# A change to a kernel

A Trainium2 kernel in Tile. Each change is traced through the code before it is run; then its result is given, and at the end why.

## The inputs

From the reference program:

~~~python
D_MODEL = 1024
BATCH = 1
SEQ = 256
DEPTH = 2
HEAD_DIM = 64
RET_HEADS = 4
FOX_HEADS = 4
RWKV_HEADS = 4
RET_W = RET_HEADS * HEAD_DIM
FOX_W = FOX_HEADS * HEAD_DIM
RWKV_W = RWKV_HEADS * HEAD_DIM
RET_CHUNK = 128
FOX_BLOCK = 128
ROPE_BASE = 10000.0
DECAY_LORA = 64
AAA_LORA = 64
GATE_LORA = 128
N_BRANCH = 3
D_FF = -(-(8 * D_MODEL) // (3 * 256)) * 256
NORM_EPS = 1e-6
RET_GN_EPS = 1e-5
RWKV_GN_EPS = 64e-5
RET_COLS = 4 * RET_W
FOX_COLS = 3 * FOX_W + FOX_HEADS
RWKV_COLS = 3 * RWKV_W + DECAY_LORA + AAA_LORA + GATE_LORA
GATE_COLS = N_BRANCH * D_MODEL
IN_COLS = RET_COLS + FOX_COLS + RWKV_COLS + GATE_COLS
kernel_name = "hybrid_retention_fox_rwkv7_gated_block"
_drawn_inputs = setup_inputs
def setup_inputs(seed: int = 0) -> dict:
    key = jax.random.key(seed)
    ks = jax.random.split(key, 32)
    f32 = jnp.float32
    nrm = lambda k, shape, s: (jax.random.normal(k, shape, f32) * s)
    L, D = DEPTH, D_MODEL
    return {
        "x": nrm(ks[0], (BATCH, SEQ, D), 1.0),
        "mix_norm": 1.0 + nrm(ks[1], (L, D), 0.02),
        "w_in": nrm(ks[2], (L, D, IN_COLS), D ** -0.5),
        "ret_gn": 1.0 + nrm(ks[3], (L, RET_W), 0.02),
        "fox_q_norm": 1.0 + nrm(ks[4], (L, HEAD_DIM), 0.02),
        "fox_k_norm": 1.0 + nrm(ks[5], (L, HEAD_DIM), 0.02),
        "fox_f_bias": 2.0 + nrm(ks[6], (L, FOX_HEADS), 0.5),
        "rwkv_mu": jax.random.uniform(ks[7], (L, RWKV_COLS), f32),
        "rwkv_w0": nrm(ks[8], (L, RWKV_W), 0.5),
        "rwkv_w2": nrm(ks[9], (L, DECAY_LORA, RWKV_W), 0.1),
        "rwkv_a0": nrm(ks[10], (L, RWKV_W), 0.1),
        "rwkv_a2": nrm(ks[11], (L, AAA_LORA, RWKV_W), 0.1),
        "rwkv_g2": nrm(ks[12], (L, GATE_LORA, RWKV_W), GATE_LORA ** -0.5),
        "rwkv_k_k": 0.85 + nrm(ks[13], (L, RWKV_W), 0.02),
        "rwkv_k_a": 1.0 + nrm(ks[14], (L, RWKV_W), 0.02),
        "rwkv_r_k": nrm(ks[15], (L, RWKV_W), 0.1),
        "rwkv_gn": 1.0 + nrm(ks[16], (L, RWKV_W), 0.02),
        "p_ret": nrm(ks[17], (L, RET_W, D), RET_W ** -0.5),
        "p_fox": nrm(ks[18], (L, FOX_W, D), FOX_W ** -0.5),
        "p_rwkv": nrm(ks[19], (L, RWKV_W, D), RWKV_W ** -0.5),
        "w_out": nrm(ks[20], (L, D, D), D ** -0.5),
        "ffn_norm": 1.0 + nrm(ks[21], (L, D), 0.02),
        "w_gate_up": nrm(ks[22], (L, D, 2 * D_FF), D ** -0.5),
        "w_down": nrm(ks[23], (L, D_FF, D), D_FF ** -0.5),
    }
def setup_inputs(seed=0):
    import zlib
    import numpy as np
    out = dict(_drawn_inputs(seed))
    spreads = {}
    factors = {'ret_gn': 6.434,
     'fox_q_norm': 8.0,
     'fox_k_norm': 8.0,
     'rwkv_k_k': 64.0,
     'rwkv_k_a': 5.611,
     'rwkv_gn': 6.255,
     'ffn_norm': 4.565}
    for name, (base, spread) in spreads.items():
        noise = np.random.default_rng([zlib.crc32(name.encode()), seed]).standard_normal(out[name].shape)
        drawn = base * np.exp(spread * noise) if base else spread * noise
        out[name] = __import__('jax').numpy.asarray(drawn.astype(out[name].dtype))
    for name, factor in factors.items():
        out[name] = (out[name] * factor).astype(out[name].dtype)
    return out
~~~

## The kernel

This version passes the check below. Parts that the changes do not touch are left out, as marked.

~~~python
from contextlib import ExitStack
import numpy as np
import concourse.bass as bass
import concourse.tile as tile
from concourse import mybir
F32 = mybir.dt.float32
F32R = mybir.dt.float32r
AF = mybir.ActivationFunctionType
ALU = mybir.AluOpType
AX = mybir.AxisListType
P = 128
T = 256
DM = 1024
KT = DM // P
DEPTH = 2
HD = 64
DFF = 2816
FT = DFF // P
C = 64
NC = T // C
B = 32
# ... lines 22 to 27 stand in the diff
    d = {}
    d["ident"] = np.eye(P, dtype=f)
    d["bones"] = (p[:, None] // HD == p[None, :] // HD).astype(f)
    d["sel"] = (p[:, None] // HD == np.arange(2)[None, :]).astype(f)
    t = np.arange(T)
    d["tri"] = np.stack([(p[:, None] + P * s) <= t[None, :] for s in range(2)], 1).astype(f)
    half = HD // 2
    inv = (10000.0 ** (-np.arange(half, dtype=f) / half)).astype(f)
    ang = (t.astype(f)[None, :] * inv[p % half][:, None]).astype(f)
    d["cos"] = np.cos(ang).astype(f)
    d["sin"] = (np.sin(ang) * np.where(p % HD < half, -1.0, 1.0)[:, None]).astype(f)
    lg = np.log1p(-np.exp2(-5.0 - np.arange(4, dtype=np.float64)))
    dist = t[None, None, :] - p[:, None, None]
    m = np.where(dist >= 0, np.exp(lg[None, :, None] * np.maximum(dist, 0)), 0.0) * HD ** -0.5
    d["retmask"] = m.astype(f)
# ... lines 43 to 45 left out
    d["smask"] = np.broadcast_to((np.arange(2 * T) % C != 0).astype(f), (P, 2 * T))
    s = p % C
    tt = np.arange(C)
    d["gmask"] = np.concatenate([s[:, None] <= tt[None, :], s[:, None] < tt[None, :]], 1).astype(f)
    d["nmask"] = ((s[:, None] // Q % 2 == 0) & (tt[None, :] // Q == s[:, None] // Q + 1)).astype(f)
    cols = [1e-6, 1e-6 * 0.5, 1e-5 * 0.5, 64e-5 * 0.5, 1.0, 10 * np.log(2.0), 0.0]
    d["cc"] = np.broadcast_to(np.array(cols, f)[None, :], (P, len(cols)))
# ... lines 53 to 75 left out
def pack_inputs(inp, depth=DEPTH):
# ... lines 77 to 83 left out
    for l in range(depth):
        fb = np.broadcast_to(f["fox_f_bias"][l][None, :], (P, 4))
# ... lines 86 to 127 left out
class Kernel:
    def __init__(self, ctx, tc, d, depth=DEPTH, debug=None):
# ... lines 130 to 134 left out
        self.raw = e(tc.tile_pool(name="raw", bufs=2))
        self.spl = e(tc.tile_pool(name="spl", bufs=4))
        self.xp = e(tc.tile_pool(name="xp", bufs=4))
        self.ps = e(tc.tile_pool(name="ps", bufs=4, space=bass.MemoryType.PSUM))
# ... lines 139 to 142 left out
        pz = self.ps.tile([P, T], F32, tag="fr", bufs=1, name="pz")
# ... lines 144 to 149 left out
        w0 = self.raw.tile([P, 2080], F32, tag="raw", name=self.nm("raw"))
# ... lines 151 to 178 left out
    def nm(self, s):
        self.uid += 1
        return f"{s}_{self.uid}"
    def blocks(self, src, n, width=P, per=8):
        raw = self.raw.tile([P, 2080], F32, tag="raw", name=self.nm("raw"))
# ... lines 184 to 188 left out
    def piece(self, raw, s, m, width=P):
        nc = self.nc
        r = raw[:, s * width:(s + m) * width]
        hi = self.spl.tile([P, 1040], F32R, tag="whi", name=self.nm("whi"))
# ... lines 193 to 202 left out
    def gemm_pair(self, src, xs, w=None, tag="mm"):
        ps = self.ps.tile([P, 2, T], F32, tag=tag, bufs=4 if tag == "mm" else 2, name=self.nm("mm"))
# ... lines 205 to 213 left out
    def rsqrt(self, pool, tag, ss, scale, eps_half, shape, bufs=None):
# ... lines 215 to 218 left out
        nc.vector.tensor_scalar(out=z, in0=ss, scalar1=0.5 * scale, scalar2=eps_half, op0=ALU.mult, op1=ALU.add)
# ... lines 220 to 223 left out
        nc.vector.scalar_tensor_tensor(out=y, in0=u, scalar=1.5, in1=y, op0=ALU.add, op1=ALU.mult)
# ... lines 225 to 237 left out
    def norm(self, l, gname, raw=None):
# ... lines 239 to 254 left out
    def rstd(self, acc, natural):
        nc = self.nc
        for j in range(4):
# ... lines 258 to 260 left out
            else:
                sq = self.xp.tile([P, 2, T], F32, tag="sq", bufs=1, name=self.nm("sq"))
                nc.scalar.activation(sq, x, AF.Square)
                nc.vector.tensor_tensor(out=acc, in0=acc, in1=sq, op=ALU.add)
        tot = self.xp.tile([P, T], F32, tag="tot", bufs=1, name=self.nm("tot"))
        nc.vector.tensor_tensor(out=tot, in0=acc[:, 0, :], in1=acc[:, 1, :], op=ALU.add)
        pss = self.ps.tile([P, T], F32, tag="fr", bufs=1, name=self.nm("pss"))
# ... lines 268 to 284 left out
    def gemm_v(self, src, width, xs):
        ps = [self.ps.tile([P, width], F32, tag="mm", name=self.nm("mv")) for _ in range(2)]
        w = self.blocks(src, KT, width=width, per=4)
        for k in range(KT):
            for t in range(2):
                self.mm3n(ps[t], xs[k], w[k], slice(t * P, (t + 1) * P), k == 0, k == KT - 1)
        return ps
    def b2(self, ap):
        return ap.unsqueeze(1).broadcast_to([P, 2, T])
    def layer(self, l):
        tc, nc, d = self.tc, self.nc, self.d
        xs, acc, w = self.norm(l, "mixg", None if l else self.w0)
        with ExitStack() as st:
            e = st.enter_context
            self.big = e(tc.tile_pool(name="big", bufs=1))
            self.t2 = e(tc.tile_pool(name="t2", bufs=13))
            self.sm = e(tc.tile_pool(name="sm", bufs=1))
# ... lines 302 to 308 stand in the diff
                        nc.tensor.transpose(ps[:, i, t * P:(t + 1) * P], self.merged[0, j // 2, t][:, o:o + P], self.c["ident"])
                hi, lo = self.split(self.t2, ps, [P, 2, T], ("t2", "t2"), scale=0.5)
                mx += [(hi[:, i, :], lo[:, i, :]) for i in range(2)]
            for j in range(4):
                ps = self.gemm_pair(d["wo"][l, j], mx)
                x = self.xp.tile([P, 2, T], F32, tag="x", bufs=5, name=self.nm("x"))
                nc.vector.tensor_tensor(out=x, in0=self.xt[j], in1=ps, op=ALU.add)
                self.xt[j] = x
        self.ffn(l)
    def mixers(self, l, xs, acc, w):
        self.y = [None] * 3
        self.merged = []
        self.need = None
        ps = self.gemm_pair(self.d["win"][l, 0], xs, w, tag="rw")
        rstd, rn = self.rstd(acc, True)
        rw = self.rwkv_in(l, xs, rstd, ps)
        clock = {"gemm": 0.0, "rwkv": 0.0}
        run = {"gemm": self.gemms(l, xs, rstd, rn), "rwkv": self.rwkv(l, rw)}
        self.start = []
        def step(n):
            try:
                clock[n] += next(run[n])
            except StopIteration:
                del run[n], clock[n]
            for m, g in self.start:
                run[m], clock[m] = g, clock["gemm"]
            self.start = []
        while run:
            n = min(clock, key=clock.get)
            if n == "gemm" and self.need is not None and self.need in run:
                n = self.need
            step(n)
    def gemms(self, l, xs, rstd, rn):
        nc, d = self.nc, self.d
# ... lines 343 to 355 stand in the diff
        for b in (0, 1, 2):
            for c in range(2):
                ps = [self.ps.tile([P, 512], F32, tag="mm", name=self.nm("mg")) for _ in range(2)]
                for k0 in (0, 4):
                    w = self.blocks(d["wgate"][l, b, c, :, k0 * 512:(k0 + 4) * 512], 4, width=512, per=2)
# ... lines 361 to 367 stand in the diff
                    gates[b, c, t] = g
            if b == 0:
# ... lines 370 to 376 stand in the diff
                for c in range(2):
                    for t in range(2):
                        ps = self.ps.tile([P, 512], F32, tag="mm", name=self.nm("pp"))
                        for k in range(2):
                            self.mm3n(ps, (y[0][:, k, :], y[1][:, k, :]), w[2 * c + k], slice(t * P, (t + 1) * P), k == 0, k == 1)
                        g = gates[bb, c, t]
# ... lines 383 to 390 stand in the diff
        xs, acc, _ = self.norm(l, "ffng")
        hs = []
        with ExitStack() as st:
            e = st.enter_context
            hp = e(tc.tile_pool(name="hp", bufs=1))
            ft = e(tc.tile_pool(name="ft", bufs=3))
            for j in range(FT // 2):
                pg = self.gemm_pair(d["wg"][l, j, 0], xs)
                if j == 0:
                    rstd, _ = self.rstd(acc, False)
                pu = self.gemm_pair(d["wg"][l, j, 1], xs)
                t = ft.tile([P, 2, T], F32, tag="t", name=self.nm("t"))
                nc.vector.tensor_tensor(out=t, in0=pg, in1=self.b2(rstd), op=ALU.mult)
                nc.scalar.activation(t, t, AF.Silu)
# ... lines 405 to 408 left out
            for j in range(4):
# ... lines 410 to 413 left out
                nc.gpsimd.tensor_tensor(out=x, in0=self.xt[j], in1=t, op=ALU.add)
                self.xt[j] = x
    def t512(self, name, dt=F32):
        return self.t2.tile([P, 2, T], dt, tag="t2", name=self.nm(name))
    def rwkv_in(self, l, xs, rstd, ps):
        nc = self.nc
        rav = self.big.tile([P, 2 * NC, 3 * C], F32, tag="q6", bufs=1, name=self.nm("rav"))
# ... lines 421 to 425 left out
        def mix(j, pj, dd):
            for i in range(2):
                nc.vector.scalar_tensor_tensor(out=dst[j][:, i, :], in0=dd[:, i, :], scalar=self.prm(l, "mu", 2 * j + i),
                                               in1=pj[:, i, 1:], op0=ALU.mult, op1=ALU.add)
        last = None
        for j in range(4):
            if j:
                ps = self.gemm_pair(self.d["win"][l, j], xs, tag="rw" if j == 1 else "mm")
            pj = self.big.tile([P, 2, T + 1], F32, tag="pj", bufs=2, name=self.nm("pj"))
# ... lines 435 to 444 left out
    def ch(ap):
        return ap.rearrange("p a (c t) -> p (a c) t", t=C)
    def rwkv(self, l, rw):
        nc, c = self.nc, self.c
        r, k, v, wg, rav = rw
        big, sm = self.big, self.sm
        pt = lambda n: self.ps.tile([P, 2, T], F32, tag="rw", bufs=2, name=self.nm(n))
        ch = self.ch
        fl = lambda t: t.rearrange("p a t -> p (a t)")
        xw = sm.tile([P, T], F32, name="xw")
        nc.scalar.activation(xw[:64, :], wg[0:64, 0, :], AF.Tanh)
        sg = sm.tile([P, T], F32, name="sg")
        nc.scalar.activation(sg, wg[:, 1, :], AF.Tanh, scale=0.5)
        nc.vector.tensor_scalar(out=sg, in0=sg, scalar1=0.5, scalar2=0.5, op0=ALU.mult, op1=ALU.add)
# ... lines 459 to 464 stand in the diff
            nc.tensor.matmul(pa[:, i, :], w2a2[64:128, i * P:(i + 1) * P], wg[64:128, 0, :], start=True, stop=True)
        hb = sm.tile([P, 12], F32, name="hb")
        nc.gpsimd.tensor_scalar(out=hb[:, 0:4], in0=self.prm(l, "w0", 0, 4), scalar1=0.5, scalar2=None, op0=ALU.mult)
        nc.gpsimd.tensor_scalar(out=hb[:, 4:6], in0=self.prm(l, "ka", 0, 2), scalar1=0.5, scalar2=None, op0=ALU.mult)
        nc.gpsimd.tensor_scalar(out=hb[:, 6:8], in0=self.prm(l, "ka", 0, 2), scalar1=-0.5, scalar2=1.0, op0=ALU.mult, op1=ALU.add)
        tw, ta = self.t512("tw"), self.t512("ta")
        for i in range(2):
            nc.scalar.activation(tw[:, i, :], pw[:, i, :], AF.Tanh, scale=0.5, bias=hb[:, i:i + 1])
            nc.scalar.activation(ta[:, i, :], pa[:, i, :], AF.Tanh, scale=0.5, bias=hb[:, 2 + i:3 + i])
        pg = pt("pg")
        for i in range(2):
# ... lines 476 to 482 stand in the diff
        nc.sync.dma_start(smask, self.dc("smask"))
        nc.vector.tensor_tensor_scan(out=fl(sc), data0=fl(smask), data1=fl(tw), initial=0.0, op0=ALU.mult, op1=ALU.add)
        pp = big.tile([P, 2 * NC, C + 1], F32, name="pdec")
        nc.gpsimd.memset(pp[:, :, 0:1], 1.0)
# ... lines 487 to 497 stand in the diff
        nc.vector.tensor_scalar(out=m, in0=pss, scalar1=1e-24, scalar2=None, op0=ALU.max)
        nc.scalar.activation(y, m, AF.Ln, scale=float(2.0 ** 20))
        nc.scalar.activation(y, y, AF.Exp, scale=-0.5, bias=self.cc(5))
        nc.scalar.activation(u, y, AF.Square)
# ... lines 502 to 509 stand in the diff
        nc.vector.scalar_tensor_tensor(out=bk[:, :, 0:C], in0=ch(ka), scalar=0.5, in1=ch(pinv), op0=ALU.mult, op1=ALU.mult)
        k2 = self.t512("k2")
        for i in range(2):
            nc.scalar.activation(k2[:, i, :], ta[:, i, :], AF.Identity, scale=hb[:, 4 + i:5 + i], bias=hb[:, 6 + i:7 + i])
        nc.vector.tensor_tensor(out=k2, in0=k2, in1=k, op=ALU.mult)
        nc.vector.tensor_tensor(out=bk[:, :, C:2 * C], in0=ch(k2), in1=ch(pinv), op=ALU.mult)
        nc.vector.tensor_tensor(out=rav[:, :, 0:C], in0=ch(r), in1=pp[:, :, 1:], op=ALU.mult)
        nc.gpsimd.tensor_copy(rav[:, :, 2 * C:], ch(v))
        rs = self.t2.tile([P, 2, NC, C], F32, tag="t2", name=self.nm("rs"))
        r4 = rav.rearrange("p (a c) x -> p a c x", a=2)
# ... lines 520 to 534 stand in the diff
        gg = big.tile([P, NU, 3 * C], F32, name="gg")
        for a in range(2):
            pg2 = [self.ps.tile([P, NC, 2 * C], F32, tag="rw", bufs=2, name=self.nm("pgm")) for _ in range(2)]
            for q in range(NC):
                for h in range(2):
                    nc.tensor.matmul(pg2[h][:, q, :], bk[hs[h], a * NC + q, :], rav[hs[h], a * NC + q, 0:2 * C],
                                     start=True, stop=True)
# ... lines 542 to 548 stand in the diff
            o = b * Q
            nc.sync.dma_start(d1[b].rearrange("u s t -> s u t"), gg[o:o + Q, :, 2 * C + o:2 * C + o + Q])
        lt = big.tile([P, Q, Q], F32, name="lt")
        for g4 in range(2):
            nc.sync.dma_start(lt[g4 * 64:(g4 + 1) * 64].rearrange("p s t -> p (s t)"), d1.rearrange("b u s t -> (b u) (s t)"))
# ... lines 554 to 566 stand in the diff
                ptr = self.ps.tile([P, 2 * NC, 64], F32, tag="rw", bufs=2, name=self.nm("ptr"))
                for q in range(NC):
                    src = bk[:, a * NC + q, :] if which else rav[:, a * NC + q, C:]
                    nc.tensor.transpose(ptr[:, 2 * q:2 * q + 2, :].rearrange("p h d -> p (h d)"), src, idn)
                if which:
                    nc.scalar.copy(gg[:, us, 0:C], ptr)
                else:
                    nc.scalar.copy(ma[0:64, us, C:], ptr[0:64])
                    mean = sm.tile([P, 2 * NC], F32, tag="mean", bufs=2, name=self.nm("mean"))
# ... lines 576 to 589 stand in the diff
            nc.vector.tensor_tensor(out=tmp[:, :, 0:n], in0=ti[:, :, 0:n],
# ... lines 591 to 618 stand in the diff
        px = self.ps.tile([P, NU, B], F32, tag="rw", bufs=2, name=self.nm("px1"))
        for u in range(NU):
            nc.tensor.matmul(px[B:C, u, :], gg[0:B, u, 2 * C + B:], t1[0:B, u, :], start=True, stop=True, tile_position=(0, B))
        nc.scalar.copy(v1[B:C], px[B:C])
        px = self.ps.tile([P, NU, B], F32, tag="rw", bufs=2, name=self.nm("px2"))
# ... lines 624 to 637 stand in the diff
                for h in range(2):
                    u = unit(a, q, h)
                    nc.tensor.matmul(pa[hs[h], q - 1, :], uw[0:64, u, C:], gg[0:64, u, 0:2 * C], start=True, stop=True,
                                     tile_position=(0, h * 64))
# ... lines 642 to 648 stand in the diff
                pS = self.ps.tile([P, 64], F32, tag="rw", bufs=2, name=self.nm("pS"))
                for h in range(2):
                    u = unit(a, q, h)
                    nc.tensor.matmul(pS[hs[h], :], gg[:, u, 0:C], uw[:, u, 0:C], start=True, stop=q == 0,
                                     tile_position=(0, h * 64))
                    if q:
                        nc.tensor.matmul(pS[hs[h], :], ar[hs[h], a, q, 0:C], S[a][q - 1][hs[h], :], start=False, stop=True)
                ns = sm.tile([P, 64], F32, tag="S", bufs=2 * NC - 2, name=self.nm("S"))
                if q == 0:
                    nc.vector.tensor_copy(ns, pS)
                else:
# ... lines 660 to 666 stand in the diff
                for h in range(2):
                    u = unit(a, q, h)
                    nc.tensor.matmul(py[hs[h], a, q, :], uw[:, u, 0:C], gg[:, u, C:2 * C], start=True, stop=q == 0,
# ... lines 670 to 679 stand in the diff
        yn = self.t512("yn")
        for a in range(2):
            nc.vector.scalar_tensor_tensor(out=yn[:, a, :], in0=py[:, a].rearrange("p c t -> p (c t)"),
                                           scalar=self.prm(l, "rgn", a), in1=rsd[:, a, :], op0=ALU.mult, op1=ALU.mult)
        nc.vector.tensor_tensor(out=yn, in0=yn, in1=bon, op=ALU.add)
        nc.vector.tensor_tensor(out=yn, in0=yn, in1=g, op=ALU.mult)
        self.dbg("rwkv", l, yn)
        self.y[2] = self.split(self.t2, yn, [P, 2, T], ("t2", "t2"))
    def fox_in(self, l, xs, rstd, rn, got):
        nc = self.nc
        q, k = self.t512("fq"), self.t512("fk")
        for j, t in ((4, q), (5, k)):
            ps = self.win(l, j, xs)
            nc.vector.tensor_tensor(out=t, in0=ps, in1=self.b2(rstd), op=ALU.mult)
            yield
        pv = self.gemm_v(self.d["wv"][l, :, 0:KT * 260], 260, xs)
        v = self.t512("fv")
        z = self.sm.tile([P, 2, 4], F32, name="fz")
        for t in range(2):
            nc.scalar.activation(v[:, t, :], pv[t][:, 0:256], AF.Copy, scale=rn[:, t:t + 1])
            nc.vector.scalar_tensor_tensor(out=z[:, t, :], in0=pv[t][:, 256:260], scalar=rn[:, t:t + 1],
                                           in1=self.prm(l, "fb", 0, 4), op0=ALU.mult, op1=ALU.add)
        got += [q, k, v, z]
        yield
    def fox(self, l, fx):
        nc, c = self.nc, self.c
        q, k, v, z = fx
        big, sm = self.big, self.sm
        fl = lambda t: t.rearrange("p a t -> p (a t)")
        pt = lambda n, shape: self.ps.tile(shape, F32, tag="fr", bufs=1, name=self.nm(n))
        na, lf = sm.tile([P, 2, 4], F32, name="na"), sm.tile([P, 2, 4], F32, name="lf")
        nc.vector.scalar_tensor_tensor(out=na, in0=z, scalar=-1.0, in1=z, op0=ALU.mult, op1=ALU.min)
# ... lines 712 to 717 stand in the diff
        crow = sm.tile([4, T], F32, name="crow")
# ... lines 719 to 725 stand in the diff
        nc.tensor.matmul(pq[:, 1, :], c["tri"][:, 0, P:T], lf[:, 0, :], start=True, stop=False)
# ... lines 727 to 735 stand in the diff
        gqk = sm.tile([P, 1], F32, name="gqk")
        nc.vector.tensor_tensor(out=gqk, in0=self.prm(l, "fq"), in1=self.prm(l, "fk"), op=ALU.mult)
        nc.vector.scalar_tensor_tensor(out=k, in0=k, scalar=gqk, in1=rk, op0=ALU.mult, op1=ALU.mult)
        sq2 = self.t512("fsq2")
        nc.scalar.activation(sq2, q, AF.Square)
        pn = pt("pn", [P, 2, 2, 2])
        for t in range(2):
            for a in range(2):
# ... lines 744 to 755 stand in the diff
                nc.tensor.matmul(pl[:, 0:n], q[s, a, t * P:(t + 1) * P], k[s, a, 0:n], start=True, stop=True)
                bias = self.sm.tile([P, T], F32, tag="fbias", bufs=2, name=self.nm("fbias"))
                nc.vector.scalar_tensor_tensor(out=bias[:, 0:n], in0=ck[:, h, 0:n], scalar=cq[:, t, h:h + 1],
                                               in1=c["foxmask"][:, T - n:T], op0=ALU.subtract, op1=ALU.add)
                nc.vector.scalar_tensor_tensor(out=lg[:, h, 0:n], in0=pl[:, 0:n], scalar=rq[:, t, a, h % 2:h % 2 + 1],
                                               in1=bias[:, 0:n], op0=ALU.mult, op1=ALU.subtract)
            nmx = sm.tile([P, 4], F32, tag="nmx", bufs=2, name=self.nm("nmx"))
            nc.vector.tensor_reduce(out=nmx, in_=lg[:, :, 0:n], axis=AX.X, op=ALU.max, negate=True)
            sums = sm.tile([P, 4], F32, tag="sums", bufs=2, name=self.nm("sums"))
            for h in range(4):
                nc.scalar.activation(lg[:, h, 0:n], lg[:, h, 0:n], AF.Exp, bias=nmx[:, h:h + 1], accum_out=sums[:, h:h + 1])
            rc = sm.tile([P, 4], F32, tag="rc", bufs=2, name=self.nm("rc"))
            nc.vector.reciprocal(rc, sums)
            for h in range(4):
                nc.vector.tensor_scalar(out=lg[:, h, 0:n], in0=lg[:, h, 0:n], scalar1=rc[:, h:h + 1], scalar2=None, op0=ALU.mult)
            for b in range(t + 1):
                px = self.ps.tile([P, 4, P], F32, tag="fr", bufs=1, name=self.nm("px"))
                for h in range(4):
                    nc.tensor.transpose(px[:, h, :], lg[:, h, b * P:(b + 1) * P], c["ident"])
                if b == 0:
# ... lines 776 to 782 stand in the diff
            vs = slice(h * 64, h * 64 + 64)
            nc.tensor.matmul(py[s, a, 0:P], v[:, 0, vs], pT0[:, h, 0:P], start=True, stop=True)
            nc.tensor.matmul(py[s, a, P:T], v[:, 0, vs], pT0[:, h, P:T], start=True, stop=False)
            nc.tensor.matmul(py[s, a, P:T], v[:, 1, vs], pT1[:, h, :], start=False, stop=True)
        self.dbg("fox", l, py)
# ... lines 788 to 794 stand in the diff
            yield
        g = self.t512("rg")
        ps = self.win(l, 8, xs)
        nc.vector.tensor_tensor(out=g, in0=ps, in1=self.b2(rstd), op=ALU.mult)
        yield
        pv = self.gemm_v(self.d["wv"][l, :, KT * 260:], 256, xs)
        v = self.t2.tile([P, 2, 4, 64], F32, tag="t2", name=self.nm("rv"))
        for t in range(2):
            nc.scalar.activation(v[:, t].rearrange("p h d -> p (h d)"), pv[t], AF.Copy, scale=rn[:, t:t + 1])
        got += [qk, g, v]
        yield
    def ret(self, l, rt):
        nc, c = self.nc, self.c
        qk, g, v = rt
# ... lines 809 to 815 stand in the diff
        cs = self.t512("cs")
        nc.sync.dma_start(cs[:, 0, :], self.dc("cos"))
        nc.sync.dma_start(cs[:, 1, :], self.dc("sin"))
# ... lines 819 to 825 stand in the diff
            nc.vector.scalar_tensor_tensor(out=v[:, t], in0=vm[:, t].unsqueeze(2).broadcast_to([P, 4, 64]),
                                           scalar=-1.0 / HD, in1=v[:, t], op0=ALU.mult, op1=ALU.add)
        sg = self.t512("rsg")
        nc.scalar.activation(sg, g, AF.Tanh, scale=0.5)
# ... lines 830 to 838 stand in the diff
            ps = self.ps.tile([P, 384], F32, tag="fr", bufs=1, name=self.nm("psc"))
            nc.tensor.matmul(ps[:, 0:T], qk[s, 2 + a, 0:P], qk[s, a, :], start=True, stop=True)
# ... lines 841 to 857 stand in the diff
        for a in range(2):
            nc.vector.scalar_tensor_tensor(out=y[:, a, :], in0=y[:, a, :], scalar=gh[:, a:a + 1], in1=rs[:, a, :], op0=ALU.mult, op1=ALU.mult)
        nc.vector.tensor_tensor(out=y, in0=y, in1=g, op=ALU.mult)
        self.dbg("ret", l, y)
        self.y[0] = self.split(self.t2, y, [P, 2, T], ("t2", "t2"))
    def dbg(self, name, l, t):
        ap = self.debug.get((name, l))
        if ap is not None:
            o = self.t512("dbg")
            self.nc.vector.tensor_copy(o, t)
            self.nc.sync.dma_start(ap, o)
    def finish(self):
        for j in range(4):
            self.nc.sync.dma_start(self.d["out"][:, 2 * j:2 * j + 2, :], self.xt[j])
def build(tc, d, depth=DEPTH, debug=None):
# ... lines 873 to 892 left out
~~~

## The check

Each version is built for the chip and then run in the instruction-level simulator with its race detector on. The run must end, and the outputs must be finite and agree with the reference within bounds. A version can fail by a data race, a semaphore race, a deadlock, NaN or inf, wrong values, a read of memory that it has not written, or a refusal by the build. The simulator fills memory that was never written with NaN and refuses most reads of bytes that still belong to an earlier tile. Tile gives a tile its slot at its first write; tiles of one tag take their slots in the order in which the code first writes them, while other ready work may be reordered; a deadlock over slots is found when the kernel is built.

## Change 1, to the kernel above

~~~diff
--- before.py
+++ after.py
@@ -22,6 +22,7 @@
 Q = 16
 NEG = 1e30
 HALF_EXP = -0.5 * float(np.exp(-0.5))
+PACE = {'gemms0': 6.0, 'gemms1': 6.0, 'gemms2': 0.0, 'gemms3': 6.0, 'gemms4': 0.0, 'gemms5': 6.5, 'rwkv0': 4.0, 'rwkv1': 4.0, 'rwkv2': 4.0, 'rwkv3': 2.0, 'rwkv4': 8.0, 'rwkv5': 6.0, 'rwkv6': 1.0, 'rwkv7': 3.0, 'rwkv8': 6.0, 'rwkv9': 3.0, 'rwkv10': 3.0, 'rwkv11': 2.0, 'rwkv12': 6.0, 'rwkv13': 4.0, 'rwkv14': 4.0, 'rwkv15': 4.0, 'rwkv16': 3.0, 'rwkv17': 1.5, 'rwkv18': 2.0, 'rwkv19': 1.0, 'fox0': 4.0, 'fox1': 4.0, 'fox2': 1.0, 'fox3': 8.0, 'fox4': 10.0, 'ret0': 6.0, 'ret1': 3.0, 'ret2': 4.0, 'ret3': 1.0}
 def _consts():
     p = np.arange(P)
     f = np.float32
@@ -302,7 +303,7 @@
             self.mixers(l, xs, acc, w)
             mx = []
             for j in range(4):
-                ps = self.ps.tile([P, 2, T], F32, tag="mm", name=self.nm("pt"))
+                ps = self.ps.tile([P, 2, T], F32, tag="rw", bufs=2, name=self.nm("pt"))
                 for i in range(2):
                     o = (2 * j + i) % 4 * P
                     for t in range(2):
@@ -343,13 +344,13 @@
         fx = []
         self.need = None
         for _ in self.fox_in(l, xs, rstd, rn, fx):
-            yield 6.0
+            yield PACE["gemms0"]
         self.start.append(("fox", self.fox(l, fx)))
         rt = []
         for _ in self.ret_in(l, xs, rstd, rn, rt):
-            yield 6.0
+            yield PACE["gemms1"]
         self.start.append(("ret", self.ret(l, rt)))
-        yield 0.0
+        yield PACE["gemms2"]
         sc = self.sm.tile([P, 2], F32, name="gsc")
         nc.vector.tensor_scalar(out=sc, in0=rn, scalar1=0.5, scalar2=None, op0=ALU.mult)
         gates = {}
@@ -361,7 +362,7 @@
                     for k in range(4):
                         for t in range(2):
                             self.mm3n(ps[t], xs[k0 + k], w[k], slice(t * P, (t + 1) * P), k0 + k == 0, k0 + k == KT - 1)
-                    yield 6.0
+                    yield PACE["gemms3"]
                 for t in range(2):
                     g = self.big.tile([P, 512], F32, tag="gate", bufs=8, name=self.nm("gate"))
                     nc.scalar.activation(g, ps[t], AF.Tanh, scale=sc[:, t:t + 1])
@@ -370,7 +371,7 @@
                 continue
             for bb in ((0, 1) if b == 1 else (2,)):
                 self.need = ("ret", "fox", "rwkv")[bb]
-                yield 0.0
+                yield PACE["gemms4"]
                 self.need = None
                 y = self.y[bb]
                 w = self.blocks(d["pp"][l, bb], 4, width=512, per=2)
@@ -383,8 +384,8 @@
                         nc.vector.scalar_tensor_tensor(out=g, in0=g, scalar=1.0, in1=ps, op0=ALU.add, op1=ALU.mult)
                         if bb:
                             m = gates[0, c, t]
-                            nc.gpsimd.tensor_tensor(out=m, in0=m, in1=g, op=ALU.add)
-                yield 6.5
+                            (nc.vector if bb == 2 else nc.gpsimd).tensor_tensor(out=m, in0=m, in1=g, op=ALU.add)
+                yield PACE["gemms5"]
         self.merged = gates
     def ffn(self, l):
         tc, nc, d = self.tc, self.nc, self.d
@@ -459,6 +460,7 @@
         lora = self.t512("lora")
         nc.sync.dma_start(fl(lora), self.d["par"][l, :, P_RES:])
         w2a2, g2 = lora[:, 0, :], lora[:, 1, :]
+        yield PACE["rwkv0"]
         pw, pa = pt("pw"), pt("pa")
         for i in range(2):
             nc.tensor.matmul(pw[:, i, :], w2a2[0:64, i * P:(i + 1) * P], xw[0:64, :], start=True, stop=True)
@@ -476,7 +478,7 @@
             nc.tensor.matmul(pg[:, i, :], g2[:, i * P:(i + 1) * P], sg, start=True, stop=True)
         g = self.t512("g")
         nc.scalar.copy(g, pg)
-        yield 4.0
+        yield PACE["rwkv1"]
         nc.vector.tensor_scalar(out=tw, in0=tw, scalar1=1.0, scalar2=None, op0=ALU.add)
         sc = self.t512("sc")
         smask = self.t512("smask")
@@ -487,11 +489,12 @@
         nc.scalar.activation(pp[:, :, 1:], ch(sc), AF.Exp, scale=HALF_EXP)
         pinv = self.t512("pinv")
         nc.scalar.activation(pinv, sc, AF.Exp, scale=-HALF_EXP)
-        yield 4.0
+        yield PACE["rwkv2"]
         kkr, sq = self.t512("kkr"), self.t512("kksq")
         for i in range(2):
             nc.scalar.activation(kkr[:, i, :], k[:, i, :], AF.Identity, scale=self.prm(l, "kk", i))
         nc.scalar.activation(sq, kkr, AF.Square)
+        yield PACE["rwkv3"]
         pss = pt("pss")
         nc.tensor.matmul(fl(pss), c["bones"], fl(sq), start=True, stop=True)
         m, y, u = self.t512("m"), self.t512("y"), self.t512("u")
@@ -502,8 +505,8 @@
         nc.vector.scalar_tensor_tensor(out=u, in0=u, scalar=-0.5, in1=m, op0=ALU.mult, op1=ALU.mult)
         nc.vector.scalar_tensor_tensor(out=y, in0=u, scalar=1.5, in1=y, op0=ALU.add, op1=ALU.mult)
         nc.vector.tensor_tensor(out=kkr, in0=kkr, in1=y, op=ALU.mult)
-        yield 8.0
-        bk = big.tile([P, 2 * NC, 2 * C], F32, tag="q4", bufs=6, name=self.nm("bk"))
+        yield PACE["rwkv4"]
+        bk = big.tile([P, 2 * NC, 2 * C], F32, tag="q4", bufs=7, name=self.nm("bk"))
         nc.vector.scalar_tensor_tensor(out=rav[:, :, C:2 * C], in0=ch(kkr), scalar=-1.0, in1=pp[:, :, 0:C], op0=ALU.mult, op1=ALU.mult)
         ka = self.t512("ka")
         nc.vector.scalar_tensor_tensor(out=ka, in0=ta, scalar=1.0, in1=kkr, op0=ALU.add, op1=ALU.mult)
@@ -520,15 +523,16 @@
         p4 = pp.rearrange("p (a c) x -> p a c x", a=2)
         pend = p4[:, :, 0:NC - 1, C:C + 1].broadcast_to([P, 2, NC - 1, C])
         nc.gpsimd.tensor_tensor(out=rs[:, :, 1:, :], in0=r4[:, :, 1:, 0:C], in1=pend, op=ALU.mult)
-        yield 6.0
+        yield PACE["rwkv5"]
         rkk = self.t512("rkk")
         for i in range(2):
             nc.vector.scalar_tensor_tensor(out=rkk[:, i, :], in0=r[:, i, :], scalar=self.prm(l, "rk", i), in1=k2[:, i, :], op0=ALU.mult, op1=ALU.mult)
+        yield PACE["rwkv6"]
         pb = pt("pb")
         nc.tensor.matmul(fl(pb), c["bones"], fl(rkk), start=True, stop=True)
         bon = self.t512("bon")
         nc.vector.tensor_tensor(out=bon, in0=v, in1=pb, op=ALU.mult)
-        yield 3.0
+        yield PACE["rwkv7"]
         NU = 4 * NC
         unit = lambda a, q, h: (a * NC + q) * 2 + h
         hs = (slice(0, 64), slice(64, P))
@@ -542,7 +546,7 @@
             for h in range(2):
                 nc.vector.tensor_tensor(out=gg[:, unit(a, 0, h):unit(a + 1, 0, 0):2, C:], in0=pg2[h],
                                         in1=c["gmask"].unsqueeze(1).broadcast_to([P, NC, 2 * C]), op=ALU.mult)
-        yield 6.0
+        yield PACE["rwkv8"]
         d1 = self.dr.tile([4, NU, Q, Q], F32, name=f"d1_{l}")
         d2 = self.dr.tile([4, NU, Q, Q], F32, name=f"d2_{l}")
         for b in range(4):
@@ -554,13 +558,13 @@
         nc.gpsimd.memset(lt.rearrange("p s t -> p (s t)")[:, 0:Q * Q:Q + 1], 1.0)
         ti = big.tile([P, 8, Q], F32, name="ti")
         nc.sync.dma_start(ti, self.dc("tinit"))
-        tt = big.tile([P, NU, C], F32, tag="q4", bufs=6, name=self.nm("tt"))
+        tt = big.tile([P, NU, C], F32, tag="q4", bufs=7, name=self.nm("tt"))
         nc.gpsimd.memset(tt[0:C], 0.0)
-        nn = big.tile([P, NU, C], F32, name="nn")
-        nc.gpsimd.tensor_tensor(out=nn[0:C], in0=gg[0:C, :, 2 * C:], in1=c["nmask"][0:C].unsqueeze(1).broadcast_to([C, NU, C]), op=ALU.mult)
         idn = c["ident"]
         ma = big.tile([P, NU, 2 * C], F32, tag="q8", bufs=2, name=self.nm("ma"))
         uw = big.tile([P, NU, 2 * C], F32, tag="q8", bufs=2, name=self.nm("uw"))
+        nn, dn = ma[C:P, :, 0:C], ma[C:P, :, C:]
+        nc.gpsimd.tensor_tensor(out=nn, in0=gg[0:C, :, 2 * C:], in1=c["nmask"][0:C].unsqueeze(1).broadcast_to([C, NU, C]), op=ALU.mult)
         for which in range(2):
             for a in range(2):
                 us = slice(a * 2 * NC, (a + 1) * 2 * NC)
@@ -576,14 +580,14 @@
                     nc.vector.tensor_reduce(out=mean[64:P], in_=ptr[64:P], axis=AX.X, op=ALU.add)
                     nc.vector.scalar_tensor_tensor(out=uw[64:P, us, 0:C], in0=mean[64:P].unsqueeze(2).broadcast_to([64, 2 * NC, 64]),
                                                    scalar=-1.0 / HD, in1=ptr[64:P], op0=ALU.mult, op1=ALU.add)
-            yield 3.0
+            yield PACE["rwkv9"]
         for u0 in range(0, NU, 8):
             pm = self.ps.tile([P, 8, 64], F32, tag="rw", bufs=2, name=self.nm("pm"))
             for u in range(8):
                 nc.tensor.matmul(pm[0:64, u, :], gg[64:P, u0 + u, 2 * C:], uw[64:P, u0 + u, 0:C], start=True, stop=True,
                                  tile_position=(64, 0))
             nc.scalar.copy(ma[0:64, u0:u0 + 8, 0:C], pm[0:64])
-        yield 3.0
+        yield PACE["rwkv10"]
         tmp = big.tile([P, 8, Q], F32, name="ttmp")
         for i in range(1, Q):
             n = i + 1
@@ -591,28 +595,27 @@
                                     in1=lt[:, 0:n, i].unsqueeze(1).broadcast_to([P, 8, n]), op=ALU.mult)
             nc.vector.tensor_reduce(out=ti[:, :, i], in_=tmp[:, :, 0:n], axis=AX.X, op=ALU.add)
             if i % 6 == 0:
-                yield 2.0
+                yield PACE["rwkv11"]
         for g4 in range(2):
             nc.sync.dma_start(d2.rearrange("b u c j -> (b u) c j")[:, g4 * 8:(g4 + 1) * 8, :].rearrange("q c j -> q (c j)"),
                               ti[g4 * 64:(g4 + 1) * 64].rearrange("p c j -> p (c j)"))
         for b in range(4):
             o = b * Q
             nc.sync.dma_start(tt[o:o + Q, :, o:o + Q], d2[b].rearrange("u c j -> c u j"))
-        yield 6.0
+        yield PACE["rwkv12"]
         for u0 in range(0, NU, 8):
             us = slice(u0, u0 + 8)
-            dn = self.t2.tile([P, 8, C], F32, tag="t2", name=self.nm("dn"))
-            nc.vector.transpose(dn[0:C], tt[0:C, us])
+            nc.vector.transpose(dn[:, us], tt[0:C, us])
             px = self.ps.tile([P, 8, C], F32, tag="rw", bufs=2, name=self.nm("pn1"))
             for u in range(8):
-                nc.tensor.matmul(px[0:C, u, :], nn[0:C, u0 + u, :], dn[0:C, u, :], start=True, stop=True)
+                nc.tensor.matmul(px[0:C, u, :], nn[:, u0 + u, :], dn[:, u0 + u, :], start=True, stop=True, tile_position=(C, 0))
             vn = self.t2.tile([P, 8, C], F32, tag="t2", name=self.nm("vn"))
             nc.scalar.copy(vn[0:C], px[0:C])
             px = self.ps.tile([P, 8, C], F32, tag="rw", bufs=2, name=self.nm("pn2"))
             for u in range(8):
                 nc.tensor.matmul(px[0:C, u, :], vn[0:C, u, :], tt[0:C, u0 + u, :], start=True, stop=True)
             nc.vector.tensor_tensor(out=tt[0:C, us], in0=tt[0:C, us], in1=px[0:C], op=ALU.add)
-        yield 4.0
+        yield PACE["rwkv13"]
         t1 = self.t2.tile([P, NU, B], F32, tag="t2", name=self.nm("t1"))
         nc.vector.transpose(t1[0:B], tt[0:B, :, 0:B])
         v1 = self.t2.tile([P, NU, B], F32, tag="t2", name=self.nm("v1"))
@@ -624,14 +627,14 @@
         for u in range(NU):
             nc.tensor.matmul(px[0:B, u, :], v1[B:C, u, :], tt[B:C, u, B:], start=True, stop=True, tile_position=(B, 0))
         nc.scalar.copy(tt[0:B, :, B:], px[0:B])
-        yield 4.0
+        yield PACE["rwkv14"]
         for u0 in range(0, NU, 4):
             pu = self.ps.tile([P, 4, 2 * C], F32, tag="rw", bufs=2, name=self.nm("pu"))
             for u in range(4):
                 nc.tensor.matmul(pu[0:64, u, :], tt[0:64, u0 + u, :], ma[0:64, u0 + u, :], start=True, stop=True)
             nc.scalar.copy(uw[0:64, u0:u0 + 4, :], pu[0:64])
-        yield 4.0
-        ar = big.tile([P, 2, NC, 2 * C], F32, tag="q4", bufs=6, name=self.nm("ar"))
+        yield PACE["rwkv15"]
+        ar = big.tile([P, 2, NC, 2 * C], F32, tag="q4", bufs=7, name=self.nm("ar"))
         for a in range(2):
             pa = self.ps.tile([P, NC - 1, 2 * C], F32, tag="rw", bufs=2, name=self.nm("par"))
             for q in range(1, NC):
@@ -642,7 +645,7 @@
             nc.vector.tensor_tensor(out=ar[:, a, 1:, :], in0=pa, op=ALU.mult,
                                     in1=p4[:, a, 0:NC - 1, C:C + 1].broadcast_to([P, NC - 1, 2 * C]))
         nc.vector.tensor_tensor(out=ar[:, :, 1:, C:], in0=ar[:, :, 1:, C:], in1=rs[:, :, 1:, :], op=ALU.add)
-        yield 3.0
+        yield PACE["rwkv16"]
         S = [[None] * NC for _ in range(2)]
         for q in range(NC - 1):
             for a in range(2):
@@ -660,7 +663,7 @@
                     nc.vector.scalar_tensor_tensor(out=ns, in0=S[a][q - 1], scalar=pp[:, a * NC + q - 1, C:C + 1], in1=pS,
                                                    op0=ALU.mult, op1=ALU.add)
                 S[a][q] = ns
-            yield 1.5
+            yield PACE["rwkv17"]
         py = self.ps.tile([P, 2, NC, C], F32, tag="ry", bufs=1, name=self.nm("py"))
         for q in range(NC):
             for a in range(2):
@@ -670,10 +673,11 @@
                                      tile_position=(0, h * 64))
                     if q:
                         nc.tensor.matmul(py[hs[h], a, q, :], S[a][q - 1][hs[h], :], ar[hs[h], a, q, C:], start=False, stop=True)
-        yield 2.0
+        yield PACE["rwkv18"]
         pyf = py.rearrange("p a c t -> p (a c t)")
         ysq = self.t512("ysq")
         nc.scalar.activation(fl(ysq), pyf, AF.Square)
+        yield PACE["rwkv19"]
         pv = pt("pv")
         nc.tensor.matmul(fl(pv), c["bones"], fl(ysq), start=True, stop=True)
         rsd = self.rsqrt(self.t2, "t2", pv, 1.0 / HD, 0.5 * 64e-5, [P, 2, T])
@@ -712,6 +716,7 @@
         nc.scalar.activation(na, na, AF.Exp)
         nc.scalar.activation(na, na, AF.Ln, bias=self.cc(4))
         nc.vector.scalar_tensor_tensor(out=lf, in0=z, scalar=0.0, in1=na, op0=ALU.min, op1=ALU.subtract)
+        yield PACE["fox0"]
         pc = pt("pc", [P, T])
         for t in range(2):
             nc.tensor.matmul(pc[0:4, :], lf[:, t, :], c["tri"][:, t, :], start=t == 0, stop=t == 1)
@@ -719,7 +724,7 @@
         nc.scalar.copy(crow, pc[0:4, :])
         dc = self.dr.tile([4, T], F32, name=f"dc_{l}")
         nc.sync.dma_start(dc, crow)
-        ck = big.tile([P, 4, T], F32, tag="q4", bufs=6, name=self.nm("ck"))
+        ck = big.tile([P, 4, T], F32, tag="q4", bufs=7, name=self.nm("ck"))
         nc.sync.dma_start(ck.rearrange("p h t -> p (h t)"), dc.rearrange("h t -> (h t)").partition_broadcast(P))
         pq = pt("pcq", [P, 2, 4])
         nc.tensor.matmul(pq[:, 0, :], c["tri"][:, 0, 0:P], lf[:, 0, :], start=True, stop=True)
@@ -727,9 +732,10 @@
         nc.tensor.matmul(pq[:, 1, :], c["tri"][:, 1, P:T], lf[:, 1, :], start=False, stop=True)
         cq = sm.tile([P, 2, 4], F32, name="cq")
         nc.vector.tensor_copy(cq, pq)
-        yield 4.0
+        yield PACE["fox1"]
         sq = self.t512("fsq")
         nc.scalar.activation(sq, k, AF.Square)
+        yield PACE["fox2"]
         pk = pt("pk", [P, 2, T])
         nc.tensor.matmul(fl(pk), c["bones"], fl(sq), start=True, stop=True)
         rk = self.rsqrt(self.t2, "t2", pk, 1.0 / HD, 0.5e-6, [P, 2, T])
@@ -744,12 +750,12 @@
                 nc.tensor.matmul(pn[:, t, a, :], sq2[:, a, t * P:(t + 1) * P], c["sel"], start=True, stop=True)
         rq = self.rsqrt(sm, "rq", pn, 1.0 / HD, 0.5e-6, [P, 2, 2, 2], 3)
         nc.vector.tensor_scalar(out=rq, in0=rq, scalar1=HD ** -0.5, scalar2=None, op0=ALU.mult)
-        yield 8.0
-        pT0 = big.tile([P, 4, T], F32, tag="q4", bufs=6, name=self.nm("pT0"))
+        yield PACE["fox3"]
+        pT0 = big.tile([P, 4, T], F32, tag="q4", bufs=7, name=self.nm("pT0"))
         pT1 = self.t2.tile([P, 4, P], F32, tag="t2", name=self.nm("pT1"))
         for t in range(2):
             n = P * (t + 1)
-            lg = big.tile([P, 4, T], F32, tag="q4", bufs=6, name=self.nm("lg"))
+            lg = big.tile([P, 4, T], F32, tag="q4", bufs=7, name=self.nm("lg"))
             for h in range(4):
                 a, s = h // 2, slice((h % 2) * 64, (h % 2) * 64 + 64)
                 pl = self.ps.tile([P, T], F32, tag="fr", bufs=1, name=self.nm("pl"))
@@ -776,7 +782,7 @@
                     nc.scalar.copy(pT0[:, :, t * P:(t + 1) * P], px)
                 else:
                     nc.scalar.copy(pT1, px)
-            yield 10.0
+            yield PACE["fox4"]
         py = self.ps.tile([P, 2, T], F32, tag="fr", bufs=1, name=self.nm("pyf"))
         for h in range(4):
             a, s = h // 2, slice((h % 2) * 64, (h % 2) * 64 + 64)
@@ -788,7 +794,7 @@
         self.y[1] = self.split(self.t2, py, [P, 2, T], ("t2", "t2"))
     def ret_in(self, l, xs, rstd, rn, got):
         nc = self.nc
-        qk = self.big.tile([P, 4, T], F32, tag="q4", bufs=6, name=self.nm("rqk"))
+        qk = self.big.tile([P, 4, T], F32, tag="q4", bufs=7, name=self.nm("rqk"))
         for j in (6, 7):
             ps = self.win(l, j, xs)
             nc.vector.tensor_tensor(out=qk[:, 2 * (j - 6):2 * (j - 6) + 2, :], in0=ps, in1=self.b2(rstd), op=ALU.mult)
@@ -809,7 +815,7 @@
         big, sm = self.big, self.sm
         fl = lambda t: t.rearrange("p a t -> p (a t)")
         b4 = lambda ap: ap.unsqueeze(1).broadcast_to([P, 4, T])
-        sw = big.tile([P, 4, T], F32, tag="q4", bufs=6, name=self.nm("rsw"))
+        sw = big.tile([P, 4, T], F32, tag="q4", bufs=7, name=self.nm("rsw"))
         for i in range(4):
             o = (i ^ 1) * 32
             nc.sync.dma_start(sw[i * 32:i * 32 + 32], qk[o:o + 32])
@@ -819,7 +825,7 @@
         nc.gpsimd.tensor_tensor(out=qk, in0=qk, in1=b4(cs[:, 0, :]), op=ALU.mult)
         nc.vector.tensor_tensor(out=sw, in0=sw, in1=b4(cs[:, 1, :]), op=ALU.mult)
         nc.vector.tensor_tensor(out=qk, in0=qk, in1=sw, op=ALU.add)
-        yield 6.0
+        yield PACE["ret0"]
         vm = sm.tile([P, 2, 4], F32, name="vm")
         nc.vector.tensor_reduce(out=vm, in_=v, axis=AX.X, op=ALU.add)
         for t in range(2):
@@ -830,9 +836,9 @@
         nc.vector.scalar_tensor_tensor(out=g, in0=sg, scalar=1.0, in1=g, op0=ALU.add, op1=ALU.mult)
         gh = sm.tile([P, 2], F32, name="rgh")
         nc.gpsimd.tensor_scalar(out=gh, in0=self.prm(l, "retgn", 0, 2), scalar1=0.5, scalar2=None, op0=ALU.mult)
-        sc = big.tile([P, 4, T], F32, tag="q4", bufs=6, name=self.nm("rsc"))
+        sc = big.tile([P, 4, T], F32, tag="q4", bufs=7, name=self.nm("rsc"))
         sc1 = self.t2.tile([P, 4, P], F32, tag="t2", name=self.nm("rsc1"))
-        rmask = big.tile([P, 4, T], F32, tag="q4", bufs=6, name=self.nm("rmask"))
+        rmask = big.tile([P, 4, T], F32, tag="q4", bufs=7, name=self.nm("rmask"))
         nc.sync.dma_start(rmask, self.dc("retmask"))
         for h in range(4):
             a, s = h // 2, slice((h % 2) * 64, (h % 2) * 64 + 64)
@@ -841,17 +847,18 @@
             nc.tensor.matmul(ps[:, T:], qk[s, 2 + a, P:T], qk[s, a, P:T], start=True, stop=True)
             nc.vector.tensor_tensor(out=sc[:, h, :], in0=ps[:, 0:T], in1=rmask[:, h, :], op=ALU.mult)
             nc.vector.tensor_tensor(out=sc1[:, h, :], in0=ps[:, T:], in1=rmask[:, h, 0:P], op=ALU.mult)
-            yield 3.0
+            yield PACE["ret1"]
         py = self.ps.tile([P, 2, T], F32, tag="fr", bufs=1, name=self.nm("pyr"))
         for h in range(4):
             a, s = h // 2, slice((h % 2) * 64, (h % 2) * 64 + 64)
             nc.tensor.matmul(py[s, a, 0:P], v[:, 0, h, :], sc[:, h, 0:P], start=True, stop=True)
             nc.tensor.matmul(py[s, a, P:T], v[:, 0, h, :], sc[:, h, P:T], start=True, stop=False)
             nc.tensor.matmul(py[s, a, P:T], v[:, 1, h, :], sc1[:, h, :], start=False, stop=True)
-        yield 4.0
         y, sq = self.t512("ry"), self.t512("rsq")
         nc.scalar.activation(sq, py, AF.Square)
         nc.scalar.copy(y, py)
+        yield PACE["ret2"]
+        yield PACE["ret3"]
         pv = self.ps.tile([P, 2, T], F32, tag="fr", bufs=1, name=self.nm("pvr"))
         nc.tensor.matmul(fl(pv), c["bones"], fl(sq), start=True, stop=True)
         rs = self.rsqrt(self.t2, "t2", pv, 1.0 / HD, 0.5e-5, [P, 2, T])
~~~

### Trace

1. Hunks in order.
- `PACE` dict is added; literal yields become lookups.
- "pt" tiles in `layer` move from PSUM tag "mm" to "rw", bufs=2.
- `gemms`: same paces; the add into `m` goes to `nc.vector` for `bb == 2`.
- `rwkv`: new yields before `pw, pa`, `pss`, `pb` and `pv`.
- Tag "q4": bufs 6 to 7 at `bk`, `tt`, `ar`, `ck`, `pT0`, `lg`, `rqk`, `rsw`, `rsc`, `rmask`.
- `nn` (own tile) and `dn` (tag "t2") become `ma[C:P, :, 0:C]` and `ma[C:P, :, C:]`; the pn1 matmul gains `tile_position=(C, 0)`.
- `fox`: new yields before `pc` and `pk`.
- `ret`: the square and copy of `py` move ahead of the yield; a second yield is added.

2. Keys. Uses are gemms0–5, rwkv0–19, fox0–4, ret0–3; the dict holds 6, 20, 5 and 4 such entries. Every lookup resolves.

3. Space. A "q4" tile is 4 × 256 × 4 = 4096 bytes per partition, so one more buffer adds 4096. The removed `nn` was 16 × 64 × 4 = 4096. Net growth is zero, and "t2" keeps 13 buffers.

4. PSUM. "mm" 4, "rw" 2, "ry" 1 and "fr" 1 make eight 2 KiB banks, as before. "pt" is [P, 2, 256] fp32, exactly 2 KiB, matching the "rw" slot. Its first write follows `mixers`, where the last "rw" tile is `pv`, read by `rsqrt`. Each "pt" is read by `split` before two more follow. Can slot order cycle? No: a "pt" release needs only its transposes and split, and no later "rw" tile.

5. Does any PSUM tile stay open over a new yield? rwkv0 stands before `pw, pa = pt(...)`, rwkv3 before `pss = pt("pss")`, rwkv6 before `pb`, rwkv19 before `pv`; in the generators "ry" has one user, `py`. In `fox`, the yields stand before `pc` and `pk`. In `ret`, `nc.scalar.copy(y, py)` now comes before the yield, so the single "fr" slot is drained sooner. The cooperative order therefore leaves no "fr" tile open over a switch.

6. Schedule by hand. `gemm` segments run at 0, 6, 12 (fq, fk, fv), 18, 24 (rqk), 30 (rg), 36 (rv). `fox` starts at 24, `ret` at 42. `rwkv` segments begin at 0, 4, 8, 12, 14, 22, 28, 29, 32, 38, 41, 44, 47, 49, 51, 57, 61, 65, 69, 72, ..., 79.5. `fox` segments: 24, 28, 32, 33, 41, 51, 61. `ret` segments: 42, 48, 51, 54, 57, 60, 64, 65.

7. "q4", seven slots. At 18 rqk, 22 bk, 28 ck, 38 tt, 41 lg and pT0: six. At 42 rsw makes seven even with the first lg counted, and that lg is finished by its own segment. At 48 rsw and that lg are over; rqk, bk, ck, tt, pT0, rsc, rmask would be seven, and bk's last read, the `which` = 1 transposes at 41, is already emitted. At 51 the second lg joins rqk, ck, tt, pT0, rsc, rmask: seven. At 69 ar comes after rqk, rsc, rmask, ck, lg and pT0 have had their last reads. Seven suffices at every point.

8. "t2", thirteen slots. The allocation of r, k, v, wg lies in lines left out; counting all four there is the heavy case. At 14: r, k, v, ta, g, pinv, kkr, m, y, u plus fq, fk, fv give 13; `sq` ends at the pss matmul, which needs nothing later, and wg was last read at 4. At 22: r, k, v, ta, g, pinv, kkr, ka plus three, 11. At 33: g, rs, bon, rg, fq, fk, fv plus three rsqrt tiles, 10. At 48: g, rs, bon, fq, fk, fv, rg, rv, rsg, sc1, 10. At 61: g, rs, bon, fv, pT1, rg, ry, rsq, t1, v1 and fox's hi, lo, 12. At 79.5: g, bon, four split halves, ysq and three rsqrt tiles, 10. The tightest point equals the slot count. Removing `dn` lowers the total at 57. The prints show no cycle.

9. Are `nn` and `dn` overlapping live bytes of `ma`? Other users write `ma[0:64, us, C:]` and `ma[0:64, u0:u0 + 8, 0:C]`, and read `ma[0:64, u0 + u, :]`. All are partitions 0–63; the new views are 64–127. `nn` takes columns 0–63, `dn` 64–127, so they are disjoint from each other too. `nn` is written over all 16 units. `dn[:, us]` covers units 0–7 on the first trip and 8–15 on the last, all 64 columns, just before its matmul. No unwritten byte is read.

10. Slot order in "q8": `ma` is now first written by gpsimd's `nn`, then `uw` by the scalar/vector segment. There are two tiles and two slots, with no third user printed. It closes.

11. Operand legality. The `nn` product reads SBUF partitions 0–63 and writes 64–127 on GpSimd; both inputs start at 0, and no PSUM is involved. Is a shifted output allowed? The Trainium skill's VectorE page treats input and output start quadrants separately; for GpSimd it says each core works on its own 16 partitions, and states no rule on a shifted output. This remains the least settled place. Start 64 with 64 partitions stays inside the array.

12. `nc.vector.transpose(dn[:, us], tt[0:C, us])` works on 32×32 blocks: [64, 8, 64], output unit step 128 elements, input 64. Each unit is two blocks wide and two high, and strides are whole rows of a unit. At that time `tt` holds only 16-wide diagonal blocks, so blockwise transposition equals transposition, as with the old tile. Both starts are multiples of 32. One input means that this transpose is not the two-input instruction of the quadrant hang.

13. The pn1 matmul: stationary `nn[:, u, :]` and moving `dn[:, u, :]` both start at partition 64, K = 64, M = 64, output `px[0:C]`. The Trainium skill's tensor-engine page says the tile position follows the operands' start partition for rows and the output's for columns, giving (64, 0). Do different row tiles meet in one bank? pn1 uses only row tile 64; pn2, at row 0, fills another "rw" tile. `pm` printed the same position and fp32 use.

14. `nc.vector` for `bb == 2`: `m` and `g` are SBUF tiles on 128 partitions, start 0. `g` was just written by VectorE; the same-engine dependency is Tile's to order, as is the earlier GpSimd write of `m`. Values are the same sum.

15. The delayed yields alter emission order only; `self.need` still drives ret, fox and rwkv to their end before `self.y[bb]` is read. `y, sq` are read after ret3 inside the same generator.

16. Weighing: no failure is met on the printed lines. The riskiest new access is the write of `nn` into partitions 64–127 from inputs at 0, closed for bytes by the `ma[0:64]` uses, with the 13-of-13 "t2" peak next. The forecast is that the version passes.

Verdict before the run: it passes the check (chance of passing: 80 in 100).

### Result

The version passed the check.

## Why change 1 passed

A near version deadlocked:

~~~text
DeadlockException: Deadlock detected!
Tile fbias_202_1301 (needed by I-1302, InstTensorScalarPtr from kernel.py::765) is waiting for a slot of tag 'fbias' of pool 'sm' (bufs=2); all of that tag's slots are held by fbias_198_1291, fbias_200_1296.
Tile pl_199_1294 (needed by I-1295, InstMatmult from kernel.py::763) is waiting for a slot of tag 'fr' of pool 'ps' (bufs=1); all of that tag's slots are held by pl_197_1289.
Tile lg_196_1288 (needed by I-1293, InstTensorScalarPtr from kernel.py::767) is waiting for a slot of tag 'q4' of pool 'big' (bufs=6); all of that tag's slots are held by ck_118_846, pT0_160_1088, rmask_194_1257, rqk_99_695, rsc_192_1255, tt_151_1052.
[cut]
~~~

From that version to this one (the hunks that bear on the fault; 4 others are left out):

~~~diff
--- before.py
+++ after.py
@@ -559,11 +559,11 @@
         ti = big.tile([P, 8, Q], F32, name="ti")
         nc.sync.dma_start(ti, self.dc("tinit"))
-        tt = big.tile([P, NU, C], F32, tag="q4", bufs=6, name=self.nm("tt"))
+        tt = big.tile([P, NU, C], F32, tag="q4", bufs=7, name=self.nm("tt"))
         nc.gpsimd.memset(tt[0:C], 0.0)
-        nn = big.tile([P, NU, C], F32, name="nn")
-        nc.gpsimd.tensor_tensor(out=nn[0:C], in0=gg[0:C, :, 2 * C:], in1=c["nmask"][0:C].unsqueeze(1).broadcast_to([C, NU, C]), op=ALU.mult)
         idn = c["ident"]
         ma = big.tile([P, NU, 2 * C], F32, tag="q8", bufs=2, name=self.nm("ma"))
         uw = big.tile([P, NU, 2 * C], F32, tag="q8", bufs=2, name=self.nm("uw"))
+        nn, dn = ma[C:P, :, 0:C], ma[C:P, :, C:]
+        nc.gpsimd.tensor_tensor(out=nn, in0=gg[0:C, :, 2 * C:], in1=c["nmask"][0:C].unsqueeze(1).broadcast_to([C, NU, C]), op=ALU.mult)
         for which in range(2):
             for a in range(2):
@@ -726,5 +725,5 @@
         dc = self.dr.tile([4, T], F32, name=f"dc_{l}")
         nc.sync.dma_start(dc, crow)
-        ck = big.tile([P, 4, T], F32, tag="q4", bufs=6, name=self.nm("ck"))
+        ck = big.tile([P, 4, T], F32, tag="q4", bufs=7, name=self.nm("ck"))
         nc.sync.dma_start(ck.rearrange("p h t -> p (h t)"), dc.rearrange("h t -> (h t)").partition_broadcast(P))
         pq = pt("pcq", [P, 2, 4])
@@ -753,9 +752,9 @@
         nc.vector.tensor_scalar(out=rq, in0=rq, scalar1=HD ** -0.5, scalar2=None, op0=ALU.mult)
         yield PACE["fox3"]
-        pT0 = big.tile([P, 4, T], F32, tag="q4", bufs=6, name=self.nm("pT0"))
+        pT0 = big.tile([P, 4, T], F32, tag="q4", bufs=7, name=self.nm("pT0"))
         pT1 = self.t2.tile([P, 4, P], F32, tag="t2", name=self.nm("pT1"))
         for t in range(2):
             n = P * (t + 1)
-            lg = big.tile([P, 4, T], F32, tag="q4", bufs=6, name=self.nm("lg"))
+            lg = big.tile([P, 4, T], F32, tag="q4", bufs=7, name=self.nm("lg"))
             for h in range(4):
                 a, s = h // 2, slice((h % 2) * 64, (h % 2) * 64 + 64)
@@ -796,5 +795,5 @@
     def ret_in(self, l, xs, rstd, rn, got):
         nc = self.nc
-        qk = self.big.tile([P, 4, T], F32, tag="q4", bufs=6, name=self.nm("rqk"))
+        qk = self.big.tile([P, 4, T], F32, tag="q4", bufs=7, name=self.nm("rqk"))
         for j in (6, 7):
             ps = self.win(l, j, xs)
@@ -817,5 +816,5 @@
         fl = lambda t: t.rearrange("p a t -> p (a t)")
         b4 = lambda ap: ap.unsqueeze(1).broadcast_to([P, 4, T])
-        sw = big.tile([P, 4, T], F32, tag="q4", bufs=6, name=self.nm("rsw"))
+        sw = big.tile([P, 4, T], F32, tag="q4", bufs=7, name=self.nm("rsw"))
         for i in range(4):
             o = (i ^ 1) * 32
@@ -838,7 +837,7 @@
         gh = sm.tile([P, 2], F32, name="rgh")
         nc.gpsimd.tensor_scalar(out=gh, in0=self.prm(l, "retgn", 0, 2), scalar1=0.5, scalar2=None, op0=ALU.mult)
-        sc = big.tile([P, 4, T], F32, tag="q4", bufs=6, name=self.nm("rsc"))
+        sc = big.tile([P, 4, T], F32, tag="q4", bufs=7, name=self.nm("rsc"))
         sc1 = self.t2.tile([P, 4, P], F32, tag="t2", name=self.nm("rsc1"))
-        rmask = big.tile([P, 4, T], F32, tag="q4", bufs=6, name=self.nm("rmask"))
+        rmask = big.tile([P, 4, T], F32, tag="q4", bufs=7, name=self.nm("rmask"))
         nc.sync.dma_start(rmask, self.dc("retmask"))
         for h in range(4):
~~~

The deciding place is tag "q4". The added fox yields move the second `lg` from clock 46 in the earlier kernel to 51, behind `rsc` and `rmask`, which are first written at 48. Seven tiles are then live: `rqk`, `ck`, `tt`, `pT0`, `rsc`, `rmask` and the new `lg`. The line `lg = big.tile([P, 4, T], F32, tag="q4", bufs=7, ...)` and its siblings give each a slot. The 4096 bytes come from `nn`, 16 × 64 × 4, which now lies in `ma[C:P, :, 0:C]`.

The near version had six. Its message names exactly those six holders with `lg_196_1288` waiting. `pl_197_1289` holds the one "fr" slot until `lg` can be written. The other heads of `ret` need "fr" after it, and they must finish before `rqk`, `rsc` and `rmask` are freed; `ck` and `pT0` wait on fox itself. `tt` waits on it too: its last reads come after `vn`, a "t2" tile first written at 57, behind the "t2" tile `pT1` at 51, which is copied from the transposes of this `lg`. The rule, as stated under The check, is that tiles of a tag get slots in code order. In the earlier kernel, at 46, the live tiles were `rqk`, `ck`, `tt`, `pT0` and `lg`, five of six, since the last read of `rsw` stands in its own segment at 42.

The trace in hindsight. Step 7 decided it: its "At 51 the second lg joins rqk, ck, tt, pT0, rsc, rmask: seven" is exactly the waiting tile and the six holders of the near version. Recounted clocks in step 6 agree. Step 16 names the `nn` write and the "t2" peak as riskiest and leaves out this count of seven of seven, which had no spare slot. Step 8 rests on left-out lines for `r`, `k`, `v` and `wg`; the result settles that "t2" does not block the build. It also settles step 11's doubt for the build and simulator only; the shifted GpSimd output on the chip is not run.

To carry over. When added yields move generators that share a pool tag, rerun the clocks and list the live tiles of that tag at each first write, against `bufs`. Check also which single-slot PSUM tile is held while that write waits.
